# A change to a kernel

A Trainium2 kernel in raw Bass. Each change is traced through the code before it is run; then its result is given, and at the end why.

## The inputs

From the reference program:

~~~python
D_MODEL = 2048
BATCH = 1
SEQ = 1024
DEPTH = 1
DEC_BATCH = 1
DEC_SEQ = 32
PAST_LEN = 512
CHUNK = 64
HEAD_DIM = 64
MIX_WIDTH = D_MODEL
N_HEADS_TOTAL = MIX_WIDTH // HEAD_DIM
H_A = 3 * N_HEADS_TOTAL // 8
H_B = 3 * N_HEADS_TOTAL // 8
H_B_KV = H_B // 3
H_C = N_HEADS_TOTAL - H_A - H_B
W_A = H_A * HEAD_DIM
W_B = H_B * HEAD_DIM
KV_B = H_B_KV * HEAD_DIM
W_C = H_C * HEAD_DIM
SB_BLOCK = 128
WINDOW = 128
B_PREV_CHUNKS = WINDOW // CHUNK
C_PREV_CHUNKS = 8
C_REACH = C_PREV_CHUNKS * CHUNK
REL_CLIP = 128
NORM_EPS = 1e-6
MASK_VALUE = -1e30
SPLIT_SIZES = (W_A, W_A, W_A, W_A, W_B, KV_B, KV_B, W_B, W_C, W_C, W_C, W_C)
D_IN = sum(SPLIT_SIZES)
kernel_name = 'hybrid_streaming_sb_swa_chunkband_step'
_drawn_inputs = setup_inputs
def setup_inputs(seed: int = 0) -> dict:
    key = jax.random.key(seed)
    ks = jax.random.split(key, 14)
    lb, lc = min(WINDOW, PAST_LEN), min(C_REACH, PAST_LEN)
    f32 = jnp.float32
    return {
        'x_prompt': jax.random.normal(ks[0], (BATCH, SEQ, D_MODEL), f32),
        'x_sample': jax.random.normal(ks[1], (DEC_BATCH, DEC_SEQ, D_MODEL), f32),
        'cache_a_k': jax.random.normal(ks[2], (DEPTH, DEC_BATCH, PAST_LEN, H_A, HEAD_DIM), f32),
        'cache_a_v': jax.random.normal(ks[3], (DEPTH, DEC_BATCH, PAST_LEN, H_A, HEAD_DIM), f32),
        'cache_b_k': jax.random.normal(ks[4], (DEPTH, DEC_BATCH, lb, H_B_KV, HEAD_DIM), f32),
        'cache_b_v': jax.random.normal(ks[5], (DEPTH, DEC_BATCH, lb, H_B_KV, HEAD_DIM), f32),
        'cache_c_k': jax.random.normal(ks[6], (DEPTH, DEC_BATCH, lc, H_C, HEAD_DIM), f32),
        'cache_c_v': jax.random.normal(ks[7], (DEPTH, DEC_BATCH, lc, H_C, HEAD_DIM), f32),
        'norm_pre': 1.0 + 0.1 * jax.random.normal(ks[8], (DEPTH, D_MODEL), f32),
        'norm_post': 1.0 + 0.1 * jax.random.normal(ks[9], (DEPTH, D_MODEL), f32),
        'w_in': jax.random.normal(ks[10], (DEPTH, D_MODEL, D_IN), f32) * D_MODEL ** -0.5,
        'w_out': jax.random.normal(ks[11], (DEPTH, MIX_WIDTH, D_MODEL), f32) * MIX_WIDTH ** -0.5,
        'attn_sinks': 0.5 * jax.random.normal(ks[12], (DEPTH, H_B), f32),
        'rel_bias': 0.1 * jax.random.normal(ks[13], (DEPTH, H_C, 2 * REL_CLIP + 1), f32),
    }
def setup_inputs(seed=0):
    import zlib
    import numpy as np
    out = dict(_drawn_inputs(seed))
    spreads = {}
    factors = {'attn_sinks': 6.947, 'rel_bias': 7.318}
    for name, (base, spread) in spreads.items():
        noise = np.random.default_rng([zlib.crc32(name.encode()), seed]).standard_normal(out[name].shape)
        drawn = base * np.exp(spread * noise) if base else spread * noise
        out[name] = jnp.asarray(drawn.astype(out[name].dtype))
    for name, factor in factors.items():
        out[name] = (out[name] * factor).astype(out[name].dtype)
    return out
~~~

## The kernel

This version passes the check below. Parts that the changes do not touch are left out, as marked.

~~~python
from contextlib import ExitStack
import concourse.bass as bass
import numpy as np
from concourse import mybir
F32, F32R, BF16 = mybir.dt.float32, mybir.dt.float32r, mybir.dt.bfloat16
ALU, ACT, AX = mybir.AluOpType, mybir.ActivationFunctionType, mybir.AxisListType
P = 128
D = 2048
KT = D // P
SEQ, DEC, PAST = 1024, 32, 512
TOK = SEQ + DEC
GROUPS = 3
# ... lines 13 to 18 left out
REP = H_B // H_BKV
# ... lines 20 to 29 left out
PIECE = 512
RING = 4
TT = SEQ // P
GATE_PARTS = 8
UNITS = [("a", i, 0) for i in range(NA)] + [("c", c, 0) for c in range(NC)] + [("b", b, r) for b in range(NB) for r in range(REP)]
NU = len(UNITS)
KV = [{"a": i, "c": NA + i, "b": NA + NC + i}[kind] for kind, i, _ in UNITS]
NEW_KV = [u == 0 or KV[u] != KV[u - 1] for u in range(NU)]
GATE_BUF = [(REP * i + r) % 2 if kind == "b" else 0 for kind, i, r in UNITS]
def tile_table():
    tiles, first = [("k", 0), ("v", 0), ("q", 0)], []
    for u, (kind, i, r) in enumerate(UNITS):
# ... lines 42 to 63 left out
STEPS = {"a": len(A_STEPS), "c": len(C_STEPS), "b": TT + 1}
STEP0 = [sum(STEPS[UNITS[v][0]] for v in range(u)) for u in range(NU + 1)]
HEADS = 2 * (TT + 1)
PV_OF = {"a": len(A_STEPS), "c": TT + 1, "b": TT + 1}
PV0 = [sum(PV_OF[UNITS[v][0]] for v in range(u)) for u in range(NU + 1)]
# ... lines 69 to 72 left out
    kind, i, r = UNITS[u]
# ... lines 74 to 82 left out
    kind = UNITS[u][0]
    return START[u][i] + (A_TURN_AT[A_STEPS[i][2]] if kind == "a" else BAND_TURN_AT[kind])
def values_at(u, n):
    kind = UNITS[u][0]
# ... lines 87 to 93 left out
ALL_STARTS = [s for u in range(NU) for s in START[u]]
# ... lines 95 to 109 left out
for n, (at, key) in enumerate(USES):
    side = sum(1 for s in ALL_STARTS if s < at) % 2
# ... lines 112 to 115 left out
        kind = UNITS[u][0]
# ... lines 117 to 126 left out
        kind = UNITS[u][0]
# ... lines 128 to 138 left out
    kind, i, r = UNITS[u]
    return SLOT[u] + (14.0 if kind != "b" or (i, r) == (0, 0) else 1.0)
def bias_at(u):
    kind, i, r = UNITS[u]
# ... lines 143 to 151 left out
        kind = UNITS[u][0]
# ... lines 153 to 180 left out
TOKSETS = ((0, 1, 2, 3), (4, 5, 6, 7, 8))
NCH = D // PIECE
LAST_PIECES = 4
P3 = 4 * TILES
CHUNKS = [(g, n) for g in range(2) for n in range(NCH)]
TILES_BEFORE = [sum(len(TOKSETS[g]) for g, _ in CHUNKS[:c]) for c in range(len(CHUNKS) + 1)]
def build(nc, x_prompt, x_sample, cache_a_k, cache_a_v, cache_b_k, cache_b_v, cache_c_k, cache_c_v,
# ... lines 188 to 190 left out
    with ctx:
# ... lines 192 to 194 left out
        def place(name, shape, dt, floats, offset=None):
            if offset is None:
                offset = at[0]
                at[0] += floats
                assert at[0] <= FLOATS, at[0]
            return nc.alloc_sbuf_tensor_at(name, shape, dt, offset=ORIGIN + 4 * offset)
        def sem(name):
            return ctx.enter_context(nc.semaphore(name))
        ACT_N = KT * TOK
        act_hi_t = place("act_hi", [P, ACT_N + P - DEC], F32R, ACT_N + P - DEC)
# ... lines 205 to 210 stand in the diff
        w_hi = place("w_hi", [P, RING, PIECE], F32R, RING * PIECE)
        mask_c = place("mask_c", [P, 512], F32, 512)
        ident = place("ident", [P, P], F32, P)
        ident_b = place("ident_b", [P, P], BF16, P // 2)
        mask_b = place("mask_b", [P, P], BF16, P // 2)
        mask_s = place("mask_s", [2 * DEC, DEC], BF16, DEC // 2)
        qbd = place("qbd", [P, 2 * DEC], F32, 2 * DEC)
        carry = place("carry", [P, 4], F32, 8)
        small = place("small", [P, 160], F32, 160)
        arena = place("arena", [P, 13892], F32, 13892)
        kT = [arena[:, TOK * i:TOK * i + TOK] for i in (0, 1)]
        qT, gT0, tmp = (arena[:, TOK * i:TOK * i + TOK] for i in (2, 3, 4))
# ... lines 223 to 230 left out
        c_s = [work[:, 640 * i:640 * i + 640] for i in (0, 1)]
        c_pt = [work[:, 1280 + 640 * i:1920 + 640 * i] for i in (0, 1)]
        c_bias = work[:, 2560:3840].rearrange("p (h c) -> p h c", h=2)
        b_s = [work[:, 514 * i:514 * i + 514].rearrange("p (h c) -> p h c", h=2) for i in (0, 1)]
        b_pt = [work[:, 1028 + 512 * i:1540 + 512 * i] for i in (0, 1)]
        b_bias = [work[:, 2052 + 512 * i:2564 + 512 * i].rearrange("p (h c) -> p h c", h=2) for i in (0, 1)]
        gT1 = work[:, 3076:3076 + TOK]
        gates = (gT0, gT1)
        x_t = [arena[:, 1152 + D * i:1152 + D * i + D] for i in range(3)]
        pre_gain = arena[:, 1152 + 3 * D:1152 + 4 * D]
# ... lines 241 to 246 stand in the diff
        sink_in = [small[:, 92 + 2 * i:94 + 2 * i] for i in (0, 1)]
        neg_sink = [small[:, 96 + 2 * i:98 + 2 * i] for i in (0, 1)]
        ssq_y, var_y = small[:, 100:136], small[:, 136:145]
        std_x, newton, std_y = small[:, 145:148], small[:, 148:149], small[:, 150:159]
        tab = arena[0:H_C, 13000:13000 + 2 * CLIP + 1]
        ext = arena[0:H_C, 13264:13264 + 384]
        ps = ctx.enter_context(nc.psum_tensor("ps", [P, 8 * 512], F32))
        def bank(b, n=512, r=P, c=0):
            return ps[0:r, 512 * b + c:512 * b + c + n]
# ... lines 256 to 262 left out
        x_in = [sem(f"x_in{i}") for i in range(3)]
        gain_in = sem("gain_in")
        x_sq, x_var, x_std, x_rstd, x_norm = (sem(n) for n in ("x_sq", "x_var", "x_std", "x_rstd", "x_norm"))
        xt_done, x_hi, x_lo = sem("xt_done"), sem("x_hi"), sem("x_lo")
        consts, zeroed = sem("consts"), sem("zeroed")
        rel_in, ext_made, ext_out, toep_out = sem("rel_in"), sem("ext_made"), sem("ext_out"), sem("toep_out")
        raw_in = [sem(f"raw_in{i}") for i in range(RING)]
        hi_made, lo_made, piece_used = sem("hi_made"), sem("lo_made"), sem("piece_used")
        proj_done, proj_out = sem("proj_done"), sem("proj_out")
        kc_in, vc_in = sem("kc_in"), sem("vc_in")
        k_stored, v_stored, cache_moved = sem("k_stored"), sem("v_stored"), sem("cache_moved")
        z_ready = sem("z_ready")
        set_free = [sem("set_free0"), sem("set_free1")]
        e_ready, e_capped, l_ready, sp_ready, sum_ready, t_ready, w_ready, carry_ready = (
            sem(n) for n in ("e_ready", "e_capped", "l_ready", "sp_ready", "sum_ready", "t_ready", "w_ready", "carry_ready"))
        s_biased, p_exp, den_made, p_normed = (sem(n) for n in ("s_biased", "p_exp", "den_made", "p_normed"))
        wt_done, pv_done = sem("wt_done"), sem("pv_done")
        gate_exp, gate_made, mix_made, mix_stored = sem("gate_exp"), sem("gate_made"), sem("mix_made"), sem("mix_stored")
        c_bias_in, b_bias_in = sem("c_bias_in"), [sem("b_bias_in0"), sem("b_bias_in1")]
        bias_made = sem("bias_made")
        mixed_in = [sem(f"mixed_in{i}") for i in range(len(MIXED_LOADS))]
        mx_hi, mx_lo = sem("mx_hi"), sem("mx_lo")
        post_in = [sem("post_in0"), sem("post_in1")]
# ... lines 286 to 292 stand in the diff
        PARTS_OUT = {"a": ((PAST, SEQ), (0, PAST), (SEQ, TOK)), "c": ((0, PAST), (PAST, SEQ), (SEQ, TOK))}
        PARTS_OUT["b"] = PARTS_OUT["c"]
        def step_no(u, i):
            return STEP0[u] + i + 1
        def band_no(u, i):
            return BAND0[u] + i + 1
        def head_no(u, t):
# ... lines 300 to 305 stand in the diff
            kind = UNITS[u][0]
            if m < TT:
                n = m + 1 if kind == "a" else min(m + 1, 2 if kind == "b" else 5)
# ... lines 309 to 319 left out
            kind, i, r = UNITS[u]
            return {"a": (cache_a_k, cache_a_v), "b": (cache_b_k, cache_b_v), "c": (cache_c_k, cache_c_v)}[kind]
        def cache_blocks(u):
# ... lines 323 to 328 stand in the diff
            def in_piece(T, q):
                what, u = TILE[T]
                if T and q < 3:
# ... lines 332 to 335 left out
                cols = unit_cols(what, u)
                n = P // len(cols)
                for s, c in enumerate(cols):
# ... lines 339 to 360 left out
            def bias_load(u):
                kind, i, r = UNITS[u]
                if kind == "c":
                    if i == 0:
                        sp.wait_ge(pv_done, PV0[u])
# ... lines 366 to 371 left out
                side = (REP * i + r) % 2
                if i == 0 and r < 2:
                    sp.wait_ge(pv_done, PV0[NA + NC])
                else:
                    sp.wait_ge(s_biased, HEAD0[u - 1])
                for s in (0, 1):
                    h = h0 + REP * s
                    sp.dma_start(b_bias[side][:, s, :], alibi[h]).then_inc(b_bias_in[side], 16)
                    sp.dma_start(sink_in[side][:, s:s + 1], attn_sinks[0, h:h + 1].partition_broadcast(P)).then_inc(b_bias_in[side], 16)
# ... lines 381 to 388 left out
            for t in range(TT + 1):
                if t >= 3:
                    sp.wait_ge(xt_done, 4 * (t - 3) + 4)
                if t < TT:
                    sp.dma_start(x_t[t % 3], x_prompt[0, P * t:P * t + P, :]).then_inc(x_in[t % 3], 16)
                else:
                    sp.dma_start(x_t[t % 3][0:DEC, :], x_sample[0]).then_inc(x_in[t % 3], 16)
# ... lines 396 to 406 left out
            for _, what, u, n in sp_plan():
# ... lines 408 to 422 left out
                elif what == "cache_values":
                    if u:
                        sp.wait_ge(pv_done, PV0[u])
# ... lines 426 to 430 left out
            def out_piece(c, pos):
                g, n = CHUNKS[c]
                pc = P3 + KT * c + pos
                if pos >= RING:
                    sp.wait_ge(piece_used, 3 * TILES + (KT - 1) * c + pos - 3)
# ... lines 436 to 439 left out
                elif pos < 3:
                    sp.wait_ge(piece_used, 3 * TILES + (KT - 1) * c - 2 + pos)
                else:
                    sp.wait_ge(y_done, TILES_BEFORE[c])
# ... lines 444 to 447 left out
                             mixed_d[P * k0:P * k1, :].rearrange("(k p) t -> p k t", p=P)).then_inc(mixed_in[n], 16)
            def gain_chunk(c):
                n = CHUNKS[c][1]
# ... lines 451 to 456 stand in the diff
                tt, half = divmod(e, 2)
                c = slice(1024 * half, 1024 * half + 1024)
                if tt < TT:
                    sp.dma_start(x_res[half], x_prompt[0, P * tt:P * tt + P, c]).then_inc(res_in[half], 16)
                else:
                    sp.dma_start(x_res[half][0:DEC, :], x_sample[0, :, c]).then_inc(res_in[half], 16)
# ... lines 463 to 475 left out
            for c, (g, n) in enumerate(CHUNKS):
                gain_chunk(c)
                for pos in range(RING, KT):
# ... lines 479 to 489 stand in the diff
            def x_tile(t):
                rows = rows_of(t)
                for g in range(4):
# ... lines 493 to 544 left out
            def stick_scores(u, i):
                m, k0, w = A_STEPS[i]
                zb, keys = z_bank((u, i)), kT[KV[u] % 2]
# ... lines 548 to 564 left out
            def band_scores(u, i):
                kind = UNITS[u][0]
                zb, keys = z_bank((u, i)), kT[KV[u] % 2]
# ... lines 568 to 571 left out
                for h in hs:
                    hp = slice(DH * h, DH * h + DH)
                    b = zb + h if kind == "b" else zb
                    if m < TT:
                        nk = P * min(m + 1, nb)
# ... lines 577 to 587 left out
            def stick_turn(u, i):
                m, k0, w = A_STEPS[i]
                zb, s = z_bank((u, i)), stick[(STEP0[u] + i) % 2]
                if m < TT:
                    for h in range(2):
                        for c in range(w // P):
                            last = nc.tensor.transpose(bank(zb + h, P, P, P * c), s[:, w * h + P * c:w * h + P * c + P], ident[:, :])
                else:
                    r = 2 * DEC
                    for c in range(4):
                        nc.tensor.transpose(bank(zb, r, P, r * c), s[0:r, P * c:P * c + P], ident[0:r, 0:r])
                    last = nc.tensor.transpose(bank(zb, r, DEC, r * 4), s[0:r, PAST:PAST + DEC], ident[0:r, 0:r])
                last.then_inc(wt_done, 1)
            def band_turn(u, i):
                kind = UNITS[u][0]
                zb = z_bank((u, i))
# ... lines 604 to 610 stand in the diff
                last.then_inc(wt_done, 1)
            def value_rows(u, blk, h):
                cached, own, keys = blk
                hp = slice(DH * h, DH * h + DH)
# ... lines 615 to 646 left out
            def band_values(u, m):
# ... lines 648 to 652 left out
                    cached_values_in(u)
                rows, blks = rows_of(m), blocks_of(u, m)
                c = P * (m % 4)
# ... lines 656 to 662 stand in the diff
                last.then_inc(pv_done, 1)
            def turn_blocks(zb, src):
                for n in range(8):
                    last = nc.tensor.transpose(bank(zb + n // 4, P, P, P * (n % 4)), src[:, P * n:P * n + P], ident[:, :])
# ... lines 667 to 673 left out
            for _, what, u, n in pe_plan():
# ... lines 675 to 684 left out
                elif what == "turn" and UNITS[u][0] == "a":
                    pe.wait_ge(w_ready, step_no(u, n))
# ... lines 687 to 707 left out
                elif what == "turn_rows":
                    set_ready(("rows", u))
                    pe.wait_ge(proj_out, 3 * TILE_OF["v", u] + 3)
                    zb = z_bank(("rows", u))
                    nc.tensor.transpose(bank(zb, P, DEC), kT[KV[u] % 2][:, SEQ:TOK], ident[:, :])
                    nc.tensor.transpose(bank(zb, P, DEC, P), tmp[:, SEQ:TOK], ident[:, :]).then_inc(z_ready, 1)
                elif what == "turn_cache":
                    set_ready(("cache", u))
                    pe.wait_ge(kc_in, 16 * (KV[u] + 1))
                    zb = z_bank(("cache", u))
# ... lines 718 to 722 left out
            def out_mm(c, pos, j):
# ... lines 724 to 726 left out
                if pos == 0 and s >= 8:
                    pe.wait_ge(y_out, s - 7)
# ... lines 729 to 733 left out
                if pos == KT - 1:
                    last.then_inc(y_done, 1)
                elif j == len(TOKSETS[g]) - 1:
                    last.then_inc(piece_used, 1)
            for c, (g, n) in enumerate(CHUNKS):
                tiles = len(TOKSETS[g])
                by_tile = LAST_PIECES if c + 1 == len(CHUNKS) else 0
                for pos in range(KT - by_tile):
                    if c == 0:
                        pe.wait_ge(mx_lo, pos + 1)
                    pe.wait_ge(lo_made, P3 + KT * c + pos + 1)
                    for j in range(tiles):
                        out_mm(c, pos, j)
                for j in range(tiles):
                    for pos in range(KT - by_tile, KT):
                        if j == 0:
                            pe.wait_ge(lo_made, P3 + KT * c + pos + 1)
                        out_mm(c, pos, j)
        @block.scalar
        def _(act):
            fn = nc.scalar.activation
            def x_std_of(t):
                rows = rows_of(t)
                act.wait_ge(x_in[t % 3], 16 * (t // 3 + 1))
                fn(squares_x[0:rows, :], x_t[t % 3][0:rows, :], ACT.Square, accum_out=ssq[0:rows, t:t + 1]).then_inc(x_sq, 1)
                act.wait_ge(x_var, t + 1)
                fn(std_x[0:rows, t % 3:t % 3 + 1], var[0:rows, t:t + 1], ACT.Sqrt).then_inc(x_std, 1)
# ... lines 761 to 766 left out
            def high(T, q):
                act.wait_ge(raw_in[q], RAW[T])
                fn(w_hi[:, q, :], w_raw[:, q, :], ACT.Copy).then_inc(hi_made, 1)
# ... lines 770 to 783 left out
            def z_view(u, i):
                m, k0, w = A_STEPS[i]
                zb = z_bank((u, i))
# ... lines 787 to 789 left out
            def turned_out(u, i):
                kind = UNITS[u][0]
                key = (u, i)
                zb = z_bank(key)
                act.wait_ge(wt_done, step_no(u, i))
                if kind == "a":
                    m, k0, w = A_STEPS[i]
                    wt = stick_wt[(STEP0[u] + i) % 2]
                    if STEP0[u] + i >= 2:
                        act.wait_ge(pv_done, STEP0[u] + i - 1)
                    if m < TT:
                        last = fn(stick_view(wt, u, i), z_view(u, i), ACT.Copy)
                    else:
                        r = 2 * DEC
                        fn(wt[:, 0:4 * r], bank(zb, 4 * r), ACT.Copy)
                        last = fn(wt[0:DEC, 4 * r:5 * r], bank(zb, r, DEC, 4 * r), ACT.Copy)
                elif kind == "c":
                    m, h = C_STEPS[i]
                    if PV0[u] + m:
                        act.wait_ge(pv_done, PV0[u] + m)
                    pt = c_pt[h]
                    if m < TT:
                        nk = P * len(blocks_of(u, m))
                        last = fn(pt[:, 0:nk], bank(zb, nk), ACT.Copy)
                    else:
                        fn(pt[:, 0:4 * DEC], bank(zb, 4 * DEC), ACT.Copy)
                        last = fn(pt[0:DEC, 4 * DEC:5 * DEC], bank(zb, DEC, DEC, 4 * DEC), ACT.Copy)
# ... lines 817 to 823 stand in the diff
                        last = fn(pt[:, :, 0:nk], z[:, :, 0:nk], ACT.Copy)
                    else:
                        fn(pt[:, :, 0:DEC], z[:, :, 0:DEC], ACT.Copy)
                        last = fn(pt[0:DEC, :, DEC:2 * DEC], z[0:DEC, :, DEC:2 * DEC], ACT.Copy)
                last.then_inc(set_free[SET[key]], 1)
            def softmax(u, i):
                kind = UNITS[u][0]
                m, hs = (i, (0, 1)) if kind == "b" else (C_STEPS[i][0], (C_STEPS[i][1],))
                rows = rows_of(m)
                nk = sum(b[2] for b in blocks_of(u, m))
# ... lines 834 to 840 stand in the diff
                key = (what, u)
                if what == "hi":
                    high(u, n)
                elif what == "exp":
                    act.wait_ge(z_ready, Z_COUNT[u, n])
                    if STEP0[u] + n >= 2:
                        act.wait_ge(wt_done, step_no(u, n) - 2)
                    fn(stick_view(stick[(STEP0[u] + n) % 2], u, n), z_view(u, n), ACT.Exp).then_inc(e_ready, 1)
                elif what == "ln":
                    act.wait_ge(e_capped, step_no(u, n))
                    e = stick_view(stick[(STEP0[u] + n) % 2], u, n)
                    fn(e, e, ACT.Ln, bias=1.0).then_inc(l_ready, 1)
                elif what == "weights":
                    act.wait_ge(t_ready, step_no(u, n))
                    e = stick_view(stick[(STEP0[u] + n) % 2], u, n)
                    fn(e, e, ACT.Exp).then_inc(w_ready, 1)
# ... lines 857 to 860 left out
                elif what == "gate":
                    act.wait_ge(proj_out, 3 * TILE_OF["g", u] + 3)
                    fn(tmp, gates[GATE_BUF[u]], ACT.Exp, scale=-1.0).then_inc(gate_exp, 1)
# ... lines 864 to 869 left out
                elif what == "values":
                    act.wait_ge(z_ready, Z_COUNT[key])
                    if KV[u] >= 2:
                        act.wait_ge(v_stored, 32 * (KV[u] - 1))
                        act.wait_ge(pv_done, PV0[units_of(KV[u] - 2)[-1] + 1])
                    fn(v_nat[KV[u] % 2][:, 0:8, :], ps[:, 512 * z_bank(key):512 * z_bank(key) + 1024].rearrange("p (b c) -> p b c", b=8),
                       ACT.Copy).then_inc(set_free[SET[key]], 1)
                elif what == "rows":
# ... lines 878 to 883 left out
                    fn(v_nat[KV[u] % 2][0:DEC, 8, :], bank(z_bank(key), P, DEC, P), ACT.Copy).then_inc(set_free[SET[key]], 1)
                elif what == "cache":
                    act.wait_ge(z_ready, Z_COUNT[key])
                    n_keys = P * cache_blocks(u)
                    fn(kcT[:, 0:n_keys], bank(z_bank(key), n_keys), ACT.Copy).then_inc(set_free[SET[key]], 1)
            def out_high(c, pos):
                pc = P3 + KT * c + pos
                act.wait_ge(raw_in[pc % RING], RAW[TILES - 1] + 16 * (pc // 4 - TILES + 1))
                fn(w_hi[:, pc % RING, :], w_raw[:, pc % RING, :], ACT.Copy).then_inc(hi_made, 1)
            def mixed_hi(pos):
                k = KORD[pos]
                act.wait_ge(mixed_in[LOAD_OF[k]], 16)
                fn(act_hi[:, k, :], act_lo[:, k, :].bitcast(F32), ACT.Copy).then_inc(mx_hi, 1)
            def std_of(tt):
                rows = rows_of(tt)
                act.wait_ge(yv_var, tt + 1)
                fn(std_y[0:rows, tt:tt + 1], var_y[0:rows, tt:tt + 1], ACT.Sqrt).then_inc(yv_std, 1)
            def squares(c, j):
                g, n = CHUNKS[c]
                s, tt = TILES_BEFORE[c] + j, TOKSETS[g][j]
                rows = rows_of(tt)
# ... lines 905 to 910 stand in the diff
                elif c + 1 < len(CHUNKS):
                    out_high(c + 1, pos + RING - KT)
            for pos in range(4):
# ... lines 914 to 917 left out
            for c, (g, n) in enumerate(CHUNKS):
                tiles = len(TOKSETS[g])
                last_chunk = c + 1 == len(CHUNKS)
                for pos in range(KT - 1):
                    if pos == KT - 2 and not last_chunk:
                        if c == NCH:
                            act.wait_ge(y_stored, 16 * len(TOKSETS[0]))
                        squares(c, 0)
                    following_high(c, pos)
                    if c == 0 and pos + 4 < KT:
                        mixed_hi(pos + 4)
                    if c == NCH and pos == 0:
                        for tt in TOKSETS[0]:
                            std_of(tt)
                for j in range(0 if last_chunk else 1, tiles):
# ... lines 933 to 940 stand in the diff
            v = nc.vector
            v.memset(act_hi_t[:, ACT_N:].bitcast(F32), 0.0)
            v.memset(act_lo_t[:, ACT_N:].bitcast(F32), 0.0).then_inc(zeroed, 1)
# ... lines 944 to 948 left out
            def refined_rstd(r, var_, s, n):
                t = newton[0:r.shape[0], :]
                v.reciprocal(r, r).then_inc(s, 1)
                dve.wait_ge(s, 4 * n + 1)
                v.scalar_tensor_tensor(t, r, var_, r, ALU.mult, ALU.mult).then_inc(s, 1)
                dve.wait_ge(s, 4 * n + 2)
                v.tensor_scalar(t, t, -0.5, 1.5, ALU.mult, ALU.add).then_inc(s, 1)
                dve.wait_ge(s, 4 * n + 3)
                v.tensor_tensor(r, r, t, ALU.mult).then_inc(s, 1)
                dve.wait_ge(s, 4 * n + 4)
            def x_scale(t):
# ... lines 960 to 962 left out
                v.tensor_scalar(var_, ssq[0:rows, t:t + 1], 1.0 / D, EPS, ALU.mult, ALU.add).then_inc(x_var, 1)
                dve.wait_ge(x_std, t + 1)
                refined_rstd(r, var_, x_rstd, t)
                v.scalar_tensor_tensor(x_t[t % 3][0:rows, :], x_t[t % 3][0:rows, :], r, pre_gain[0:rows, :],
                                       ALU.mult, ALU.mult).then_inc(x_norm, 1)
# ... lines 968 to 987 left out
            def tile_out(T, g):
# ... lines 989 to 1006 left out
                v.tensor_scalar(d, bank(g, GN), SCALE, None, ALU.mult).then_inc(proj_out, 1)
            def make_gate(u, c):
# ... lines 1009 to 1012 left out
                v.tensor_scalar(tmp[:, part], tmp[:, part], 1.0, None, ALU.add).then_inc(gate_made, 1)
# ... lines 1014 to 1016 left out
                v.tensor_tensor(g[:, part], g[:, part], tmp[:, part], ALU.mult).then_inc(gate_made, 1)
            def mix(u, k):
# ... lines 1019 to 1023 left out
                v.tensor_tensor(g[:, a:b], bank(O_BANK, b - a), g[:, a:b], ALU.mult).then_inc(mix_made, 1)
            def stick_chain(u, i):
                m, k0, w = A_STEPS[i]
                zb, s = z_bank((u, i)), stick[(STEP0[u] + i) % 2]
# ... lines 1028 to 1050 left out
            def biased(u, i):
                kind = UNITS[u][0]
                m, hs = heads_of(u, i)
                rows = rows_of(m)
# ... lines 1055 to 1070 stand in the diff
                    v.tensor_tensor_reduce(out=s, in0=z, in1=bias, scale=-1.0, scalar=floor, op0=ALU.add, op1=ALU.min,
                                           accum_out=neg_max[0:rows, t:t + 1]).then_inc(s_biased, 1)
            def normed(u, i):
                kind = UNITS[u][0]
                m, hs = heads_of(u, i)
                rows = rows_of(m)
                nk = sum(b[2] for b in blocks_of(u, m))
                dve.wait_ge(p_exp, head_no(u, 2 * m + hs[-1]))
                t0 = 2 * m + hs[0]
                v.reciprocal(rden[0:rows, t0:t0 + len(hs)], row_sum[0:rows, t0:t0 + len(hs)]).then_inc(den_made, 1)
# ... lines 1081 to 1087 stand in the diff
                if kind == "c":
                    dve.wait_ge(c_bias_in, 32 * i + 32)
                    if i == 0:
                        dve.wait_ge(consts, CONSTS + 3)
                    for h in (0, 1):
                        v.tensor_scalar(c_bias[:, h, 0:3 * P], mask_c[:, 0:3 * P], c_bias[:, h, 3 * P:3 * P + 1], None, ALU.add)
                        last = v.tensor_tensor(c_bias[:, h, 4 * P:5 * P], c_bias[:, h, 4 * P:5 * P], mask_c[:, 3 * P:4 * P], ALU.add)
                else:
                    dve.wait_ge(b_bias_in[GATE_BUF[u]], 64 * ((REP * i + r) // 2 + 1))
                    last = v.tensor_scalar(neg_sink[GATE_BUF[u]], sink_in[GATE_BUF[u]], -1.0, None, ALU.mult)
                last.then_inc(bias_made, 1)
                dve.wait_ge(bias_made, u - NA + 1)
            for _, what, u, n in dve_plan():
# ... lines 1101 to 1104 left out
                elif what == "cap":
                    dve.wait_ge(e_ready, step_no(u, n))
# ... lines 1107 to 1127 left out
            def with_gain(c, j):
                g, n = CHUNKS[c]
                s = TILES_BEFORE[c] + j
                rows = rows_of(TOKSETS[g][j])
                dve.wait_ge(post_in[c % 2], 16 * (c // 2 + 1))
                dve.wait_ge(y_sq, s + 1)
                v.tensor_tensor(y[0:rows, j, PIECE * n:PIECE * n + PIECE], bank(s % 8, 512, rows),
                                post_gain[c % 2][0:rows, :], ALU.mult).then_inc(y_out, 1)
            def variance(tt):
                vy = var_y[0:rows_of(tt), tt:tt + 1]
# ... lines 1138 to 1155 stand in the diff
            for pos in range(4):
                low(P3 + pos)
                mixed_lo(pos)
            for c, (g, n) in enumerate(CHUNKS):
                tiles = len(TOKSETS[g])
                last_chunk = c + 1 == len(CHUNKS)
                for pos in range(KT - 1):
                    if pos == KT - 2 and not last_chunk:
                        with_gain(c, 0)
                    following_low(c, pos)
# ... lines 1166 to 1182 stand in the diff
                        variance(tt)
        @block.gpsimd
        def _(pool):
            gp = nc.gpsimd
            gp.dma_start(tab, rel_bias[0]).then_inc(rel_in, 16)
            gp.memset(ident[:, :], 0.0).then_inc(consts, 1)
            gp.memset(ident_b[:, :], 0.0).then_inc(consts, 1)
            gp.memset(mask_b[:, :], NEG).then_inc(consts, 1)
            gp.memset(mask_s[:, :], NEG).then_inc(consts, 1)
            pool.wait_ge(consts, 4)
            for m in (ident, ident_b):
                gp.affine_select(out=m[:, :], in_=m[:, :], compare_op=ALU.not_equal, fill=1.0, base=0,
# ... lines 1195 to 1197 left out
            gp.affine_select(out=mask_s[:, :], in_=mask_s[:, :], compare_op=ALU.is_ge, fill=0.0, base=DEC,
                             pattern=[[1, DEC]], channel_multiplier=-1).then_inc(consts, 1)
            pool.wait_ge(consts, 8)
            gp.affine_select(out=mask_s[0:DEC, :], in_=mask_s[0:DEC, :], compare_op=ALU.is_ge, fill=0.0, base=0,
                             pattern=[[1, DEC]], channel_multiplier=-1).then_inc(consts, 1)
            gp.memset(mask_c[:, :], 0.0).then_inc(consts, 1)
            pool.wait_ge(consts, CONSTS + 1)
            gp.memset(mask_c[0:64, 7 * CHUNK:8 * CHUNK], NEG).then_inc(consts, 1)
            pool.wait_ge(consts, CONSTS + 2)
            gp.memset(mask_c[64:128, 0:CHUNK], NEG).then_inc(consts, 1)
            pool.wait_ge(consts, CONSTS + 3)
# ... lines 1209 to 1222 stand in the diff
def alibi_table():
    def geometric(m):
        start = 2.0 ** (-8.0 / m)
        return [start ** (i + 1) for i in range(m)]
    c = 2 ** int(np.floor(np.log2(H_B)))
# ... lines 1228 to 1252 left out
~~~

## The check

Each version is built for the chip and then run in the instruction-level simulator with its race detector on. The run must end, and the outputs must be finite and agree with the reference within bounds. A version can fail by a data race, a semaphore race, a deadlock, NaN or inf, wrong values, a read of memory that it has not written, or a refusal by the build. The simulator fills memory that was never written with NaN and refuses most reads of bytes that still belong to an earlier tile.

## Change 1, to the kernel above

~~~diff
--- before.py
+++ after.py
@@ -205,6 +205,8 @@
         act_lo_t = place("act_lo", [P, ACT_N + P - DEC], F32R, ACT_N + P - DEC)
         act_hi = act_hi_t[:, 0:ACT_N].rearrange("p (k t) -> p k t", k=KT)
         act_lo = act_lo_t[:, 0:ACT_N].rearrange("p (k t) -> p k t", k=KT)
+        res_hi = place("res_hi", [P, KT, TOK], F32, 0, 0)
+        res_lo = place("res_lo", [P, KT, TOK], F32, 0, ACT_N + P - DEC)
         ring0 = at[0]
         w_raw = place("w_raw", [P, RING, PIECE], F32, RING * PIECE)
         w_lo = place("w_lo", [P, RING, PIECE], F32R, 0, ring0)
@@ -241,6 +243,7 @@
         squares_x = arena[:, 1152 + 4 * D:1152 + 4 * D + D // 2].bitcast(BF16)
         y = arena[:, 0:5 * D].rearrange("p (t c) -> p t c", t=5)
         post_gain = [arena[:, 5 * D + 512 * i:5 * D + 512 * i + 512] for i in (0, 1)]
+        x_res_all = arena[:, 5 * D + 1024:6 * D + 1024]
         x_res = [arena[:, 5 * D + 1024 + 1024 * i:5 * D + 2048 + 1024 * i] for i in (0, 1)]
         ssq, var = small[:, 0:9], small[:, 9:18]
         neg_max, row_sum, rden = (small[:, 20 + 18 * i:38 + 18 * i] for i in range(3))
@@ -286,7 +289,8 @@
         y_done, y_sq, y_out = sem("y_done"), sem("y_sq"), sem("y_out")
         yv_sum, yv_var, yv_std, yv_rstd = (sem(n) for n in ("yv_sum", "yv_var", "yv_std", "yv_rstd"))
         res_in = [sem("res_in0"), sem("res_in1")]
-        fin_made, y_stored = sem("fin_made"), sem("y_stored")
+        late_res_in = [sem(f"late_res_in{i}") for i in range(5)]
+        fin_made, second_made, second_scaled, y_stored, first_stored = sem("fin_made"), sem("second_made"), sem("second_scaled"), sem("y_stored"), sem("first_stored")
         w_in_v = w_in[0].rearrange("(k p) c -> p k c", p=P)
         w_out_v = w_out[0].rearrange("(k p) c -> p k c", p=P)
         CONSTS = 9
@@ -300,6 +304,8 @@
             return HEAD0[u] + t + 1
         def pv_no(u, n):
             return PV0[u] + n + 1
+        def late_res(j):
+            return (res_hi, res_lo)[j // 2][:, 8 * (j % 2):8 * (j % 2) + 8, P:3 * P]
         def rows_of(t):
             return P if t < TT else DEC
         def blocks_of(u, m):
@@ -323,6 +329,13 @@
             return 1 if UNITS[u][0] == "b" else 4
         def units_of(kv):
             return [u for u in range(NU) if KV[u] == kv]
+        def half_of(j, half):
+            tt = TOKSETS[1][j]
+            rows = rows_of(tt)
+            o = y[0:rows, j, 1024 * half:1024 * half + 1024]
+            if tt < TT:
+                return o.rearrange("p (k c) -> p k c", c=256), late_res(j)[:, 4 * half:4 * half + 4, :]
+            return o, x_res[half][0:rows, :]
         block = ctx.enter_context(nc.Block())
         @block.sync
         def _(sp):
@@ -451,6 +464,14 @@
                 if c >= 2:
                     sp.wait_ge(y_out, TILES_BEFORE[c - 1])
                 sp.dma_start(post_gain[c % 2], norm_post[0, PIECE * n:PIECE * n + PIECE].partition_broadcast(P)).then_inc(post_in[c % 2], 16)
+            def late_residual(j):
+                tt = TOKSETS[1][j]
+                if tt < TT:
+                    sp.wait_ge(y_done, TILES_BEFORE[NCH])
+                    sp.dma_start(late_res(j), x_prompt[0, P * tt:P * tt + P, :].rearrange("p (k c) -> p k c", c=256)).then_inc(late_res_in[j], 16)
+                else:
+                    sp.wait_ge(fin_made, 2 * len(TOKSETS[0]))
+                    sp.dma_start(x_res_all[0:DEC, :], x_sample[0]).then_inc(late_res_in[j], 16)
             def residual(e):
                 if e >= 2:
                     sp.wait_ge(fin_made, e - 1)
@@ -479,11 +500,18 @@
                     out_piece(c, pos)
                     if c == NCH and pos >= 8:
                         residual(pos - 8)
+                    if c == NCH + 1 and pos in (7, 9, 11, 13):
+                        late_residual(pos // 2 - 3)
                 if c + 1 < len(CHUNKS):
                     for pos in range(RING):
                         out_piece(c + 1, pos)
-            for e in range(KT - 8, 2 * (TT + 1)):
-                residual(e)
+            late_residual(4)
+            for j, tt in enumerate(TOKSETS[1]):
+                sp.wait_ge(fin_made, 2 * len(TOKSETS[0]) + j + 1)
+                if tt < TT:
+                    sp.dma_start(y_prompt[0, P * tt:P * tt + P, 0:1024], y[:, j, 0:1024]).then_inc(first_stored, 16)
+                else:
+                    sp.dma_start(y_sample[0, :, 0:1024], y[0:DEC, j, 0:1024]).then_inc(first_stored, 16)
         @block.tensor
         def _(pe):
             mm = nc.tensor.matmul
@@ -604,7 +632,7 @@
                 m, hs = (i, (0, 1)) if kind == "b" else (C_STEPS[i][0], (C_STEPS[i][1],))
                 rows = rows_of(m)
                 for h in hs:
-                    s = b_s[i % 2][:, h, :] if kind == "b" else c_s[h]
+                    s = b_s[(STEP0[u] + i) % 2][:, h, :] if kind == "b" else c_s[h]
                     for n, (_, _, keys) in enumerate(blocks_of(u, m)):
                         at_ = (bank(zb + h, rows, keys, rows * n) if kind == "b" else bank(zb, rows, keys, rows * n))
                         last = nc.tensor.transpose(at_, s[0:rows, P * n:P * n + keys], ident[0:rows, 0:rows])
@@ -656,7 +684,7 @@
                 for b, blk in enumerate(blks):
                     for h in range(2):
                         hp = slice(DH * h, DH * h + DH)
-                        pt = b_pt[m % 2][:, 256 * h:256 * h + 256] if kind == "b" else c_pt[h]
+                        pt = b_pt[(PV0[u] + m) % 2][:, 256 * h:256 * h + 256] if kind == "b" else c_pt[h]
                         last = mm(ps[hp, 512 * O_BANK + c:512 * O_BANK + c + rows], value_rows(u, blk, h),
                                   pt[0:blk[2], rows * b:rows * b + rows],
                                   start=(b == 0), stop=(b == len(blks) - 1), skip_group_check=True)
@@ -817,7 +845,7 @@
                 else:
                     m = i
                     act.wait_ge(pv_done, PV0[u] + m - 1)
-                    pt = b_pt[m % 2].rearrange("p (h k) -> p h k", h=2)
+                    pt = b_pt[(PV0[u] + m) % 2].rearrange("p (h k) -> p h k", h=2)
                     z = ps[:, 512 * zb:512 * zb + 1024].rearrange("p (h k) -> p h k", h=2)
                     if m < TT:
                         nk = P * len(blocks_of(u, m))
@@ -834,7 +862,7 @@
                 for h in hs:
                     t = 2 * m + h
                     act.wait_ge(s_biased, head_no(u, t))
-                    s = b_s[i % 2][0:rows, h, 0:nk + 1] if kind == "b" else c_s[h][0:rows, 0:nk]
+                    s = b_s[(STEP0[u] + i) % 2][0:rows, h, 0:nk + 1] if kind == "b" else c_s[h][0:rows, 0:nk]
                     fn(s, s, ACT.Exp, bias=neg_max[0:rows, t:t + 1], scale=-1.0,
                        accum_out=row_sum[0:rows, t:t + 1]).then_inc(p_exp, 1)
             for _, what, u, n in act_plan():
@@ -905,6 +933,13 @@
                 act.wait_ge(y_done, s + 1)
                 fn(y[0:rows, j, PIECE * n:PIECE * n + PIECE], bank(s % 8, 512, rows), ACT.Square,
                    accum_out=ssq_y[0:rows, 4 * tt + n:4 * tt + n + 1]).then_inc(y_sq, 1)
+            def scale_second(j):
+                tt = TOKSETS[1][j]
+                rows = rows_of(tt)
+                act.wait_ge(yv_rstd, 4 * (tt + 1))
+                act.wait_ge(y_out, TILES_BEFORE[2 * NCH - 1] + j + 1)
+                o = y[0:rows, j, 1024:D]
+                fn(o, o, ACT.Identity, scale=std_y[0:rows, tt:tt + 1]).then_inc(second_scaled, 1)
             def following_high(c, pos):
                 if pos + RING < KT:
                     out_high(c, pos + RING)
@@ -933,8 +968,12 @@
                     squares(c, j)
                     if last_chunk and j:
                         std_of(TOKSETS[1][j - 1])
+                    if last_chunk and j > 1:
+                        scale_second(j - 2)
                 if last_chunk:
                     std_of(TOKSETS[1][-1])
+                    scale_second(tiles - 2)
+                    scale_second(tiles - 1)
                 following_high(c, KT - 1)
         @block.vector
         def _(dve):
@@ -1055,16 +1094,15 @@
                 nk = sum(b[2] for b in blocks_of(u, m))
                 zb = z_bank((u, i))
                 dve.wait_ge(z_ready, Z_COUNT[u, i])
-                if i >= 2:
-                    dve.wait_ge(wt_done, step_no(u, i) - 2)
+                dve.wait_ge(wt_done, step_no(u, i) - 2)
                 a = (2 * P if kind == "b" else 5 * P) - nk if m < TT else 0
                 if kind == "b":
                     side = GATE_BUF[u]
-                    v.tensor_copy(b_s[i % 2][0:rows, :, nk], neg_sink[side][0:rows, :])
+                    v.tensor_copy(b_s[(STEP0[u] + i) % 2][0:rows, :, nk], neg_sink[side][0:rows, :])
                 for h in hs:
                     t = 2 * m + h
                     if kind == "b":
-                        s, z, bias, floor = b_s[i % 2][0:rows, h, 0:nk], bank(zb + h, nk, rows), b_bias[side][0:rows, h, a:a + nk], \
+                        s, z, bias, floor = b_s[(STEP0[u] + i) % 2][0:rows, h, 0:nk], bank(zb + h, nk, rows), b_bias[side][0:rows, h, a:a + nk], \
                             neg_sink[side][0:rows, h:h + 1]
                     else:
                         s, z, bias, floor = c_s[h][0:rows, 0:nk], bank(zb, nk, rows), c_bias[0:rows, h, a:a + nk], -NEG
@@ -1081,7 +1119,7 @@
                 dve.wait_ge(den_made, band_no(u, i))
                 for h in hs:
                     t = 2 * m + h
-                    s = b_s[i % 2][0:rows, h, 0:nk] if kind == "b" else c_s[h][0:rows, 0:nk]
+                    s = b_s[(STEP0[u] + i) % 2][0:rows, h, 0:nk] if kind == "b" else c_s[h][0:rows, 0:nk]
                     v.tensor_scalar(s, s, rden[0:rows, t:t + 1], None, ALU.mult).then_inc(p_normed, 1)
             def make_bias(u):
                 kind, i, r = UNITS[u]
@@ -1138,18 +1176,24 @@
                 v.tensor_reduce(vy, ssq_y[0:rows_of(tt), 4 * tt:4 * tt + 4], AX.X, ALU.add).then_inc(yv_sum, 1)
                 dve.wait_ge(yv_sum, tt + 1)
                 v.tensor_scalar(vy, vy, 1.0 / D, EPS, ALU.mult, ALU.add).then_inc(yv_var, 1)
-            def finish(g, j, half):
-                tt = TOKSETS[g][j]
-                rows = rows_of(tt)
-                sy = std_y[0:rows, tt:tt + 1]
+            def scale_of(tt):
+                dve.wait_ge(yv_std, tt + 1)
+                refined_rstd(std_y[0:rows_of(tt), tt:tt + 1], var_y[0:rows_of(tt), tt:tt + 1], yv_rstd, tt)
+            def finish(j, half):
+                tt = TOKSETS[0][j]
                 if half == 0:
-                    dve.wait_ge(yv_std, tt + 1)
-                    refined_rstd(sy, var_y[0:rows, tt:tt + 1], yv_rstd, tt)
+                    scale_of(tt)
                 cols = slice(1024 * half, 1024 * half + 1024)
-                dve.wait_ge(y_out, TILES_BEFORE[NCH * (g + 1) - 1] + j + 1)
-                dve.wait_ge(res_in[half], 16 * (tt + 1))
-                v.scalar_tensor_tensor(y[0:rows, j, cols], y[0:rows, j, cols], sy, x_res[half][0:rows, :],
-                                       ALU.mult, ALU.add).then_inc(fin_made, 1)
+                dve.wait_ge(y_out, TILES_BEFORE[NCH - 1] + j + 1)
+                dve.wait_ge(res_in[half], 16 * (j + 1))
+                v.scalar_tensor_tensor(y[:, j, cols], y[:, j, cols], std_y[:, tt:tt + 1], x_res[half], ALU.mult, ALU.add).then_inc(fin_made, 1)
+            def finish_first(j):
+                tt = TOKSETS[1][j]
+                scale_of(tt)
+                dve.wait_ge(y_out, TILES_BEFORE[2 * NCH - 1] + j + 1)
+                dve.wait_ge(late_res_in[j], 16)
+                o, r = half_of(j, 0)
+                v.scalar_tensor_tensor(o, o, std_y[0:rows_of(tt), tt:tt + 1], r, ALU.mult, ALU.add).then_inc(fin_made, 1)
             def following_low(c, pos):
                 if KT * c + pos + RING < KT * len(CHUNKS):
                     low(P3 + KT * c + pos + RING)
@@ -1166,17 +1210,15 @@
                     if c == 0 and pos + 4 < KT:
                         mixed_lo(pos + 4)
                     if c == NCH and 4 <= pos < 4 + 2 * len(TOKSETS[0]):
-                        finish(0, (pos - 4) // 2, pos % 2)
+                        finish((pos - 4) // 2, pos % 2)
                 for j in range(0 if last_chunk else 1, tiles):
                     with_gain(c, j)
                     if last_chunk:
                         variance(TOKSETS[1][j])
                         if j:
-                            finish(1, j - 1, 0)
-                            finish(1, j - 1, 1)
+                            finish_first(j - 1)
                 if last_chunk:
-                    finish(1, tiles - 1, 0)
-                    finish(1, tiles - 1, 1)
+                    finish_first(tiles - 1)
                 following_low(c, KT - 1)
                 if c == NCH - 1:
                     for tt in TOKSETS[0]:
@@ -1209,14 +1251,21 @@
             for cache, out, n in ((cache_b_k, bk_s, WINDOW), (cache_b_v, bv_s, WINDOW), (cache_c_k, ck_s, PAST), (cache_c_v, cv_s, PAST)):
                 gp.dma_start(out[0, 0, 0:n - DEC].rearrange("t h d -> t (h d)"),
                              cache[0, 0, DEC:n].rearrange("t h d -> t (h d)")).then_inc(cache_moved, 16)
-            for tt in range(TT + 1):
+            for tt in TOKSETS[0]:
                 pool.wait_ge(fin_made, 2 * tt + 2)
-                j = tt if tt < 4 else tt - 4
+                gp.dma_start(y_prompt[0, P * tt:P * tt + P, :], y[:, tt, :]).then_inc(y_stored, 16)
+            for j, tt in enumerate(TOKSETS[1]):
+                pool.wait_ge(second_scaled, j + 1)
+                pool.wait_ge(late_res_in[j], 16)
+                o, r = half_of(j, 1)
+                gp.tensor_tensor(o, o, r, ALU.add).then_inc(second_made, 1)
+                pool.wait_ge(second_made, j + 1)
                 if tt < TT:
-                    gp.dma_start(y_prompt[0, P * tt:P * tt + P, :], y[:, j, :]).then_inc(y_stored, 16)
+                    gp.dma_start(y_prompt[0, P * tt:P * tt + P, 1024:D], y[:, j, 1024:D]).then_inc(y_stored, 16)
                 else:
-                    gp.dma_start(y_sample[0], y[0:DEC, j, :]).then_inc(y_stored, 16)
+                    gp.dma_start(y_sample[0, :, 1024:D], y[0:DEC, j, 1024:D]).then_inc(y_stored, 16)
             pool.wait_ge(y_stored, 16 * (TT + 1))
+            pool.wait_ge(first_stored, 16 * len(TOKSETS[1]))
             pool.wait_ge(k_stored, 32 * (NA + NB + NC))
             pool.wait_ge(v_stored, 32 * (NA + NB + NC))
             pool.wait_ge(cache_moved, 64)
~~~

### Trace

1. Hunks in order.
- `res_hi`, `res_lo`: F32 views at offsets 0 and `ACT_N + P - DEC`, over `act_hi_t` and `act_lo_t`.
- `x_res_all`: one 2048-column view over both `x_res` halves.
- Semaphores: five `late_res_in`, `second_made`, `second_scaled`, `first_stored`.
- `late_res(j)` and `half_of(j, half)`: index helpers.
- SP: `late_residual`, its calls in chunk 5 and the one after the loops, and stores of first halves.
- `b_s` and `b_pt` parity becomes `(STEP0[u] + i) % 2` and `(PV0[u] + m) % 2`.
- ACT: `scale_second`.
- DVE: `biased` always waits `wt_done`; `finish` is for group 0 only; `finish_first` is new.
- Pool: adds the residual to second halves, stores them, and waits for `first_stored`.

2. Parity of `b_s`. Sites: the copy and view in `biased`, `softmax`, `normed`, `band_turn`; all take `(STEP0[u] + i) % 2`. The wait is `wt_done >= step_no(u, i) - 2 = STEP0[u] + i - 1`, so turns through global step `STEP0[u] + i - 2`, the last user of that parity, have finished. A b unit has 9 steps: step 8 of one unit and step 0 of the next now take different buffers, and step 0 waits for step 7. In steady state this closes.

3. Does the c to b change collide? If `STEP0` is odd there, `b_s[1]` (columns 514 to 1027) meets `c_s[1]` (640 to 1279), and the wait leaves the last c turn open. The b bias load for `i == 0 and r < 2` waits `pv_done >= PV0[NA + NC]`, all c values. `make_bias` waits `b_bias_in` for that load, and `biased` needs the bias made by it. Every c turn and value product is therefore over before any b score is written. `b_pt`, at 1028 to 2051, is protected likewise.

4. Can the unconditional wait hang? At the first step of a later b unit it asks for turn 7 of the previous unit. In the earlier code, steps 8 and 0 shared buffer 0 with no `wt_done` wait, and the passing check means that turn 8 was already ordered before that write. Turn 7 precedes turn 8 on PE, so the new wait asks for less than was already true, and the plans are unchanged. For c units `c_s[0]` gives the same argument with step `(8, 0)`. The first c unit has `c_bias_in` behind `pv_done >= PV0[u]`. No cycle.

5. Parity of `b_pt`. ACT and `band_values` both use `(PV0[u] + m) % 2`. ACT waits `pv_done >= PV0[u] + m - 1`, which covers product `PV0[u] + m - 2`, the same parity. At m = 0 that is product 7 of the unit before; product 8 reads the other buffer. Both sites agree.

6. Residual rows over the activations. `late_res(0)` is `res_hi[:, 0:8, 128:384]`, j = 1 rows 8 to 15, j = 2 and 3 the same in `res_lo`. SP waits `y_done >= TILES_BEFORE[4] = 16`. Group 0 holds tokens 0 to 511, so its matmul reads are finished; the Trainium skill's tensor-engine page says matmuls complete in program order. Group 1 reads tokens 512 up. Does tile 8 reach further? The padding of 96 columns at the end suggests a 128-column read from 1024, which runs to columns 0 to 95 of the next k. Columns 128 to 383 stay clear of it; `out_mm`'s operands are left out. Earlier writes to these bytes (mixed loads, `mixed_hi`, `mixed_lo`) precede chunk 0's matmuls through `mx_lo`, hence also `y_done`.

7. Shapes. The source row 2048 = 8 x 256, destination [128, 8, 256]. Half 0 takes k 0 to 3, half 1 takes k 4 to 7; `o` is rearranged to [128, 4, 256]. They match. For tile 8 `x_res_all` ends at 6 x 2048 + 1024 = 13312, inside 13892; `x_res[half][0:32]` covers its halves. Its load waits `fin_made >= 8`, the last group 0 reader of both halves. Calls: `pos` 7, 9, 11, 13 give j = 0, 1, 2, 3. `residual(pos - 8)` still gives e = 0 to 7, tiles 0 to 3, so dropping the tail loop loses nothing `finish` needs.

8. Counts. `fin_made`: 4 x 2 + 5 = 13. SP waits 9 to 13 in j order; Pool waits 2, 4, 6, 8. `y_stored`: four group 0 stores give 64, what ACT waits before `squares(4, 0)`; later stores need `second_scaled`, so nothing else can fill that count. Final 144 = 16 x 9 and `first_stored` 80 = 16 x 5. DMA completion counts are full sums, as the Trainium skill's DMA page demands.

9. Last chunk, ACT against DVE. ACT: squares(0); squares(1), std(4); squares(2), std(5), scale_second(0); squares(3), std(6), scale_second(1); squares(4), std(7), scale_second(2); then std(8), scale_second(3), scale_second(4). DVE: gain and variance 0; gain and variance 1, `finish_first(0)`; and so on. scale_second(0) needs `yv_rstd >= 20`, set in `finish_first(0)`, which needs only std(4). Gain(2) needs squares(2), issued before scale_second(0). At the end scale_second(4) needs `finish_first(4)`, which needs std(8), already issued, and `late_res_in[4]`, which SP issues before its store waits. `following_low(c, KT - 1)` has no piece left after the last chunk. No ring of waits.

10. Ownership of `y`. `scale_second(j)` waits `y_out >= 31 + j + 1`, so all gains on tile j, including columns 1024 to 2047, are written. `finish_first` touches columns 0 to 1023 only. Pool waits `second_scaled` before its in-place add, then its own `second_made` before the DMA, and SP waits `fin_made`. Are `std_y` columns disturbed? Each tile has its own column; ACT reads after the fourth `yv_rstd` increment, and `newton` stays on DVE.

11. Operands. Pool's `tensor_tensor` has SBUF operands only, and the Trainium skill bars Pool from PSUM. ACT's Identity with a `[rows, 1]` scale is an ordinary per-partition pointer. `res_hi` is written by DMA before either reader, each waiting `late_res_in[j]`.

12. Weighing: no fault appears. The riskiest access is the DMA into live activation tensors while PE still runs group 1; `y_done >= 16` and columns 128 to 383 close it, with the hidden matmul operand the remaining doubt. The forecast is that the version will pass.

Verdict before the run: it passes the check (chance of passing: 86 in 100).

### Result

The version passed the check. It also gave the right result on a Trainium2 chip.

## Why change 1 passed

A near version failed with a data race:

~~~text
RaceCondition: Single-core race (core 0)
READ(arena_64) without proper synchronization with prior op WRITE(arena_64) that updates late_res_in4 to 32, but this READ only waited on late_res_in4 >= 16. The prior op is SDMA packets on HWDGE queue of SP (qSPDynamicHW) engines 0,1,2,3,4,5,6,7,8,9,10,11,12,13,14,15 (#564 on engine 0).
Prior Instruction I-1097 :  SP DMACopy wait:S[fin_made]>=8 out=[dt.float32@arena_64_set+11264:[[13892, 32], [1, 2048]]] in=[dt.float32@in_x_sample_dram_set:[[2048, 32], [1, 2048]]] queue=qSPDynamicHW mode=Copy oob_is_err=True cce_op=AluOpType.bypass single_packet=False ant_dge_precooked=True  update:S[late_res_in4]+=16
[cut]
~~~

From that version to this one:

~~~diff
--- before.py
+++ after.py
@@ -501,5 +501,5 @@
                     if c == NCH and pos >= 8:
                         residual(pos - 8)
-                    if c == NCH + 1 and pos % 2 and pos > 6:
+                    if c == NCH + 1 and pos in (7, 9, 11, 13):
                         late_residual(pos // 2 - 3)
                 if c + 1 < len(CHUNKS):
~~~

The place that the near version broke is the number of loads per `late_res_in[j]`. `finish_first` waits `dve.wait_ge(late_res_in[j], 16)` and Pool waits `pool.wait_ge(late_res_in[j], 16)`, so each semaphore may receive only one load.

The printed loop is `for pos in range(RING, KT)`, positions 4 to 15. With `pos in (7, 9, 11, 13)`, `pos // 2 - 3` gives 0, 1, 2, 3. Tile 8's load comes once, from `late_residual(4)` after the loops.

The near version's `pos % 2 and pos > 6` also admits 15, and 15 // 2 - 3 = 4. It issues the load of `x_res_all[0:DEC, :]` twice. The message fits: the write waits `S[fin_made]>=8`, goes to offset 11264 (5 x 2048 + 1024), reads `in_x_sample_dram`, and takes `late_res_in4` to 32, while the read waited only for 16. The reader is not named; likely it is DVE's `finish_first(4)` or Pool's add.

The rule comes from the message: a wait on a DMA's semaphore orders a read after that DMA's write only if it reaches that write's own count. The Trainium skill's DMA page adds that two DMAs in flight sharing a semaphore can fill the count early. What the near version does on a chip is not run.

The trace in hindsight. The forecast was right. Step 7 decided it: calls for j = 0, 1, 2, 3, with tile 8 loaded apart. The trace did not go on to count `late_res_in` against its wait of 16; step 8 counts `fin_made`, `y_stored` and `first_stored`.

Step 9 is too broad where it says `finish_first(0)` "needs only std(4)". That holds for the `yv_rstd` increments in `scale_of`, which `scale_second(0)` awaits; after them `finish_first(0)` also waits `y_out` for 31 + 0 + 1 = 32 and `late_res_in[0]` for 16. That load waits `y_done` for 16, reached by the end of chunk 3, so no ring follows.

Step 6 rested on the left-out operand of `out_mm`. The simulator pass settles that doubt for the race detector, and the chip run gave the right result. Step 4's claim that the plans are unchanged follows from the diff, which has no hunk in them.

To carry over. When a change adds loads from inside a loop and again after it, and each semaphore may receive only one load, list every loop position the condition admits and check that the total increments equal the reader's wait.
